# A change to a kernel

A Trainium2 kernel in raw Bass. Each change is traced through the code before it is run; then its result is given, and at the end why.

## The inputs

From the reference program:

~~~python
D_MODEL = 1024
BATCH = 1
SEQ = 512
DEPTH = 1
RET_HEADS = 4
RET_DK = 64
RET_DV = 128
RET_CHUNK = 128
NSA_HEADS = 8
NSA_GROUPS = 2
NSA_HPG = NSA_HEADS // NSA_GROUPS
NSA_DH = 64
CMP_LEN = 32
CMP_STRIDE = 16
CMP_HIDDEN = 128
SLC_LEN = 64
SLC_TOPK = 16
WIN = 512
NSA_QB = 64
D_FF = ((8 * D_MODEL + 3 * 256 - 1) // (3 * 256)) * 256
ROPE_THETA = 10000.0
EPS = 1e-6
NEG = -1e30
FORCE = 1e6
IN_SIZES = (RET_HEADS * RET_DK, RET_HEADS * RET_DK, RET_HEADS * RET_DV, RET_HEADS * RET_DV,
            NSA_HEADS * NSA_DH,
            NSA_GROUPS * NSA_DH, NSA_GROUPS * NSA_DH,
            NSA_GROUPS * NSA_DH, NSA_GROUPS * NSA_DH,
            NSA_GROUPS * NSA_DH, NSA_GROUPS * NSA_DH,
            3 * NSA_HEADS)
IN_COLS = sum(IN_SIZES)
IN_SPLITS = tuple(int(v) for v in np.cumsum(IN_SIZES)[:-1])
MIX_WIDTH = RET_HEADS * RET_DV + NSA_HEADS * NSA_DH
kernel_name = 'hybrid_retention_nsa_block'
_drawn_inputs = setup_inputs
def setup_inputs(seed: int = 0) -> dict:
    key = jax.random.key(seed)
    k = jax.random.split(key, 20)
    def nrm(kk, shape, s):
        return jax.random.normal(kk, shape, jnp.float32) * s
    L, D, DH = DEPTH, D_MODEL, NSA_DH
    return {
        'x': nrm(k[0], (BATCH, SEQ, D), 1.0),
        'c': nrm(k[1], (BATCH, D), 1.0),
        'ln_mix_g': 1.0 + nrm(k[2], (L, D), 0.02),
        'ln_ffn_g': 1.0 + nrm(k[3], (L, D), 0.02),
        'w_ada': nrm(k[4], (L, D, 6 * D), 0.5 * D ** -0.5),
        'b_ada': nrm(k[5], (L, 6 * D), 0.01),
        'w_in': nrm(k[6], (L, D, IN_COLS), D ** -0.5),
        'cmp_pe_k': nrm(k[7], (L, CMP_LEN, DH), 0.02),
        'cmp_w1_k': nrm(k[8], (L, CMP_LEN * DH, CMP_HIDDEN), (CMP_LEN * DH) ** -0.5),
        'cmp_w2_k': nrm(k[9], (L, CMP_HIDDEN, DH), CMP_HIDDEN ** -0.5),
        'cmp_pe_v': nrm(k[10], (L, CMP_LEN, DH), 0.02),
        'cmp_w1_v': nrm(k[11], (L, CMP_LEN * DH, CMP_HIDDEN), (CMP_LEN * DH) ** -0.5),
        'cmp_w2_v': nrm(k[12], (L, CMP_HIDDEN, DH), CMP_HIDDEN ** -0.5),
        'w_out': nrm(k[13], (L, MIX_WIDTH, D), MIX_WIDTH ** -0.5),
        'w_ff_gate': nrm(k[14], (L, D, D_FF), D ** -0.5),
        'w_ff_up': nrm(k[15], (L, D, D_FF), D ** -0.5),
        'w_ff_down': nrm(k[16], (L, D_FF, D), D_FF ** -0.5),
        'ln_final_g': 1.0 + nrm(k[17], (D,), 0.02),
    }
def setup_inputs(seed=0):
    import zlib
    import numpy as np
    out = dict(_drawn_inputs(seed))
    spreads = {}
    factors = {'ln_mix_g': 8.0,
     'ln_ffn_g': 8.0,
     'b_ada': 5.059,
     'cmp_pe_k': 8.0,
     'cmp_w1_k': 4.308,
     'cmp_w2_k': 4.128,
     'cmp_pe_v': 51.091,
     'ln_final_g': 8.009}
    for name, (base, spread) in spreads.items():
        noise = np.random.default_rng([zlib.crc32(name.encode()), seed]).standard_normal(out[name].shape)
        drawn = base * np.exp(spread * noise) if base else spread * noise
        out[name] = jnp.asarray(drawn.astype(out[name].dtype))
    for name, factor in factors.items():
        out[name] = (out[name] * factor).astype(out[name].dtype)
    return out
~~~

## The kernel

This version passes the check below. Parts that the changes do not touch are left out, as marked.

~~~python
from contextlib import ExitStack
import numpy as np
import concourse.bass as bass
from concourse import mybir
F32 = mybir.dt.float32
F32R = mybir.dt.float32r
ALU = mybir.AluOpType
ACT = mybir.ActivationFunctionType
AX = mybir.AxisListType
P = 128
T, D, DFF = 512, 1024, 2816
TT, KT, FT = T // P, D // P, DFF // P
# ... lines 13 to 19 left out
EPS = 1e-6
# ... lines 21 to 28 left out
CHUNKS = [(C_CMP, 512), (C_WIN, 280), (C_Q, 512), (C_RQK, 512), (C_RG, 512), (C_RV, 512)]
K_CMP, K_WIN, K_Q, K_RQK, K_RG, K_RV = range(6)
UPC = 4
# ... lines 32 to 39 left out
PIECES = [[(0, HALF), (HALF, D)]] * (TT - 1) + [[(0, HALF), (HALF, 768), (768, D)]]
# ... lines 41 to 60 left out
RAW = 7
EARLY = 8
ADA = [1, 0, 2, 4, 3, 5]
ADA_START = 16
# ... lines 65 to 67 left out
ADA_OPS = 2 * ADA_START
K_ID, K_MASK, K_ROPE, K_CMASK, K_VALID, K_CROPE = 0, 128, 256, 768, 896, 900
# ... lines 70 to 72 left out
def chunk_of(u):
    return (u % 2, u // 2) if u < 2 * UPC else divmod(u, UPC)
def stream():
    items = []
    for q in range(UPC):
        items += [("early", 4 * q + j) for j in range(4)] + [("w", 2 * q), ("w", 2 * q + 1)]
    a = ADA_START
    for u in range(2 * UPC - 1, UNITS):
        if u >= 2 * UPC:
            items.append(("w", u))
        if u < ADA_FFN:
            upto = min(ADA_LAST, ADA_START - (-(ADA_LAST - ADA_START) * (u - 2 * UPC + 1) // ADA_UNITS))
# ... lines 85 to 90 left out
def block_kernel(nc, x, c, ln_mix_g, ln_ffn_g, w_ada, b_ada, w_in, cmp_pe_k, cmp_w1_k, cmp_w2_k,
# ... lines 92 to 98 left out
    for kind, j in items:
        if kind == "w":
            last_w = j
        elif kind == "ada":
            ada_after.setdefault(last_w, []).append(j)
    def ada_ops(j):
        return 4 * (j // 2 + 1) if j < ADA_START else ADA_OPS + j - ADA_START + 1
    with ExitStack() as ctx:
        KB = 1024
        BASE = 16512
        def at(name, shape, dt, kb):
            return nc.alloc_sbuf_tensor_at(name, shape, dt, offset=BASE + int(kb * KB))
# ... lines 111 to 115 left out
        hTh = at("hTh", [P, KT, T], F32R, 0)
        hTl = at("hTl", [P, KT, T], F32R, 16)
        ga1 = at("ga1", [P, D], F32, 32)
        ga2 = at("ga2", [P, D], F32, 36)
        gfin = at("gfin", [P, D], F32, 40)
        acc2 = at("acc2", [P, D], F32, 40)
        pairsT = at("pairsT", [P, 2, NG, PAIRS], F32, 36)
        wh = at("wh", [P, SPLIT, D], F32R, 44)
        wl = at("wl", [P, SPLIT, D], F32R, 60)
        raw = at("raw", [P, RAW, D], F32, 76)
        acc = at("acc", [P, 2, D], F32, 104)
        cst = at("cst", [P, K_N], F32, 112)
        R = 122
        xT = at("xT", [P, KT, T], F32, R)
        early = at("early", [P, EARLY, D], F32, R + 16)
        xs = at("xs", [P, TT, D], F32, R + 54)
        hf = at("hf", [P, 2, T], F32, R + 70)
        junk = at("junk", [P, D], F32, R + 74)
# ... lines 134 to 149 left out
        mix = at("mix", [P, 2, D], F32, R + 66)
# ... lines 151 to 159 left out
        wxh = at("wxh", [P, OUT_TAIL, D], F32R, R + 16)
        wxl = at("wxl", [P, OUT_TAIL, D], F32R, R + 32)
        x1 = at("x1", [P, TT, D], F32, R)
        act = at("act", [P, FT, T], F32, R + 16)
        ah = at("ah", [P, SPLIT, T], F32R, R + 60)
        al = at("al", [P, SPLIT, T], F32R, R + 68)
        xb = at("xb", [P, 2, D], F32, R + 76)
        sg = at("sg", [P, 2, T], F32, R + 76)
        h2 = at("h2", [P, 2, 4, P], F32, 108)
        BD = small("BD", [P, NG, HPG * DH])
        w2 = small("w2", [P, 2, DH])
        identR = small("identR", [P, P], F32R)
# ... lines 172 to 178 stand in the diff
        crow = at("crow", [KT, P], F32, R + 53.25)
        ones = at("ones", [P, P], F32, R + 52.125)
        onesR = at("onesR", [P, P], F32R, R + 53.25)
        ssq = small("ssq", [P, TT])
        part = small("part", [P, 3])
        rstd = small("rstd", [P, TT])
        expo = small("expo", [P, TT])
        gates = small("gates", [P, TT, 3 * NH])
        rgt = small("rgt", [P, NH])
        mnc = small("mnc", [P, NH])
# ... lines 189 to 193 left out
        ident = cst[:, K_ID:K_ID + P]
# ... lines 195 to 200 left out
        ps = ctx.enter_context(nc.psum_tensor("ps", [P, 8, 512], F32))
# ... lines 202 to 205 left out
        rows_in, biases_in, ident_in, const_in, w1_in, w2_in = sem("rows_in"), sem("biases_in"), sem("ident_in"), sem("const_in"), sem("w1_in"), sem("w2_in")
        bias1_in, bias2_in = sem("bias1_in"), sem("bias2_in")
        gfin_in, decay_in = sem("gfin_in"), sem("decay_in")
        x_in = [sem(f"x_in{t}") for t in range(TT)]
        xagain_in = sem("xagain_in")
        out_done = [sem(f"out_done{t}") for t in range(TT)]
        w_hi, w_lo, w_lo2, unit_used, ada_used = sem("w_hi"), sem("w_lo"), sem("w_lo2"), sem("unit_used"), sem("ada_used")
        ones_set, rowsT, cols_ok, c_silu, mod_sum, mod_read = (sem(n) for n in ("ones_set", "rowsT", "cols_ok", "c_silu", "mod_sum", "mod_read"))
# ... lines 214 to 216 left out
        sq_done, xn_done, xT_ps, xT_ok, h_hi, h_lo = (sem(n) for n in ("sq_done", "xn_done", "xT_ps", "xT_ok", "h_hi", "h_lo"))
# ... lines 218 to 221 left out
        consts_r, var_ok, rstd_ok = sem("consts_r"), sem("var_ok"), sem("rstd_ok")
# ... lines 223 to 232 left out
        xn_done2 = sem("xn_done2")
# ... lines 234 to 237 left out
        def unit(u):
            if u < U0_OUT:
                ch, q = chunk_of(u)
                c0, n = CHUNKS[ch]
                k = 2 * q
                return (w_in[k * P:(k + 2) * P, c0:c0 + n].rearrange("(k p) n -> p k n", p=P),
# ... lines 244 to 275 left out
        def size(u):
            return 2 * CHUNKS[chunk_of(u)[0]][1] if u < U0_OUT else D
        @block.sync
        def _(sp):
            def refill(n):
                if n >= RAW:
                    kind, j = ring[n - RAW]
                    if kind == "w":
                        wait_low(sp, j)
                    else:
                        sp.wait_ge(ada_used, ada_ops(j))
                kind, j = ring[n]
                slot = n % RAW
                if kind == "w":
                    src, view = unit(j)
                    sp.dma_start(view(raw[:, slot, :]), src).then_inc(raw_in[slot], 16)
                else:
                    g, k = divmod(j, KT)
                    col = ADA[g] * D
                    sp.dma_start(raw[:, slot, :], w_ada[k * P:(k + 1) * P, col:col + D]).then_inc(raw_in[slot], 16)
            def load_early(j):
                if j >= EARLY:
                    sp.wait_ge(ada_used, ada_ops(j - EARLY))
                q, kh, i = j // 4, j // 2 % 2, j % 2
                col = ADA[i] * D + 2 * q * P
                sp.dma_start(early[:, j % EARLY, :].rearrange("p (k n) -> p k n", k=4),
                             w_ada[4 * kh * P:4 * (kh + 1) * P, col:col + 2 * P].rearrange("(k p) n -> p k n", p=P))\
# ... lines 303 to 315 stand in the diff
                    i = (j - 9) // 2
                    sp.dma_start(w1[:, i, :, :], (cmp_w1_k, cmp_w1_v)[i].rearrange("(j p) n -> p j n", p=P)).then_inc(w1_in, 16)
                if (kind, j) == ("w", 14):
                    sp.dma_start(masks[:, :], consts[:, K_N:K_N + T]).then_inc(masks_in, 16)
                if (kind, j) == ("w", U0_OUT):
                    sp.wait_ge(pairs_ps, 2 * NG)
                    sp.dma_start(decay[:, :, :], decays).then_inc(decay_in, 16)
                if (kind, j) == ("w", U0_GU + 34):
                    sp.wait_ge(mod_read, 10)
                    sp.dma_start(gfin[:, :], ln_final_g.partition_broadcast(P)).then_inc(gfin_in, 16)
                if (kind, j) == ("w", U0_GU - 1):
                    sp.wait_ge(st_ps, NG * STEPS)
                    sp.wait_ge(cs_ps, TT)
                    for t in range(TT):
                        sp.dma_start(x1[:, t, :], x[t * P:(t + 1) * P, :]).then_inc(xagain_in, 16)
                refill(ring.index((kind, j)))
            for t in range(TT):
                sp.wait_ge(y_ok, t + 1)
                sp.dma_start(out[t * P:(t + 1) * P, 0:HALF], xb[:, t % 2, 0:HALF]).then_inc(out_done[t], 16)
            for t in range(TT):
                sp.wait_ge(out_done[t], 32)
        @block.gpsimd
        def _(pool):
            pool.memset(rows[:, :], 0.0).then_inc(ones_set, 1)
# ... lines 340 to 343 left out
            for dst, src in ((24, b_ada[0:2 * D]), (40, b_ada[3 * D:5 * D])):
                v = src.rearrange("(r n) -> r n", n=P)
                pool.dma_start(rows[dst:dst + v.shape[0], :], v).then_inc(biases_in, 16)
            for dst, pe_ in ((56, cmp_pe_k), (72, cmp_pe_v)):
                pool.dma_start(rows[dst:dst + CL // 2, :].rearrange("j (l d) -> j l d", d=DH),
                               pe_.rearrange("(j l) d -> j l d", l=2)).then_inc(biases_in, 16)
            def low(u):
                slot, count = place[("w", u)]
                n = size(u)
                pool.wait_ge(raw_in[slot], count)
                pool.wait_ge(w_hi, u + 1)
                hi, lo = split(u, n)
                pool.tensor_tensor(lo, raw[:, slot, 0:n], hi.bitcast(F32), ALU.subtract).then_inc(w_lo2, 1)
            def power(n, buf):
                pool.wait_ge(var_ok, n)
# ... lines 359 to 366 stand in the diff
            pool.wait_ge(mod_read, 7)
            pool.memset(mcol[:, :, :], 0.0).then_inc(mcol_set, 1)
            for u in range(U0_OUT, UNITS):
                for i in {U0_OUT: (0, 1), U0_OUT + 2: (2,), U0_OUT + 4: (3,)}.get(u, ()):
                    power(N_RET + i, yss[:, :])
                if u == U0_GU + SPLIT:
                    for t in range(TT):
                        power(N_X1 + t, rstd[:, t:t + 1])
                low(u)
            for t in range(TT):
                power(N_X2 + t, rstd[:, t:t + 1])
        @block.scalar
        def _(a):
# ... lines 380 to 387 left out
            def high(u):
                slot, count = place[("w", u)]
                n = size(u)
                a.wait_ge(raw_in[slot], count)
                if U0_GU <= u < U0_GU + SPLIT:
                    wait_used(u - SPLIT - OUT_TAIL)
                elif u >= U0_GU or SPLIT <= u < U0_OUT + SPLIT:
                    wait_used(u - SPLIT)
                if U0_OUT <= u < U0_GU or u >= U0_DOWN:
                    a.wait_ge(w_scaled, u - U0_OUT + 1 if u < U0_GU else U_OUT + u - U0_DOWN + 1)
                a.activation(split(u, n)[0], raw[:, slot, 0:n], ACT.Copy).then_inc(w_hi, 1)
            a.wait_ge(ones_set, 1)
            for dst, src in ((8, ln_mix_g), (16, ln_ffn_g)):
                v = src.rearrange("(r n) -> r n", n=P)
                a.dma_start(rows[dst:dst + v.shape[0], :], v).then_inc(rows_in, 16)
            a.dma_start(w2[:, 0, :], cmp_w2_k).then_inc(w2_in, 16)
            a.dma_start(w2[:, 1, :], cmp_w2_v).then_inc(w2_in, 16)
            a.wait_ge(cT, 1)
            a.activation(cs[:, :], ps[:, 5, 0:KT], ACT.Silu).then_inc(c_silu, 1)
            for t in range(0, TT, 2):
                a.wait_ge(x_in[t], 16)
                if t:
                    a.wait_ge(sq_done, t // 2)
# ... lines 411 to 429 stand in the diff
                    a.wait_ge(h_lo, k - 1)
                a.activation(hf[:, k % 2, :], xT[:, k, :], ACT.Identity, bias=mods[:, 1, k:k + 1],
# ... lines 432 to 441 stand in the diff
                for t in tiles:
                    if ch == K_WIN:
                        a.wait_ge(unit_used, 2 * UPC)
                    elif t < TT - 1:
                        a.wait_ge(o_ps, (TT - 1) * max(ch - 1, 0) + t + 1)
                    else:
                        a.wait_ge(unit_used, max(UPC * (ch + 1), 2 * UPC - 1))
                    if ch in (K_Q, K_RQK):
                        a.wait_ge(roped, TT * (ch - 2) + t + 1)
                    if ch == K_CMP:
                        kv = ps[:, t, 0:2 * P].rearrange("p (b d) -> p b d", d=DH).unsqueeze(2).broadcast_to([P, 2 * NG, 2, DH])
                        a.activation(twice[:, t], kv, ACT.Copy)
                        a.activation(stage[:, t, 0:P], ps[:, t, 2 * P:3 * P], ACT.Copy)
                        ins = a.activation(V[:, t, 0, :, 0:DH], ps[:, t, 384:512].rearrange("p (g d) -> p g d", g=NG), ACT.Copy)
                    elif ch == K_Q:
                        ins = a.activation(stage[:, t, :], ps[:, t, :], ACT.Copy)
                    elif ch == K_WIN:
                        keys, rest = win_out(t)
                        a.activation(stage[:, t, P:2 * P], keys, ACT.Copy)
                        a.activation(V[:, t, 1, :, 0:DH], rest[:, 0:P].rearrange("p (g d) -> p g d", g=NG), ACT.Copy)
                        ins = a.activation(gates[:, t, :], rest[:, P:P + 3 * NH], ACT.Tanh, scale=0.5)
                    elif ch == K_RQK:
                        ins = a.activation(stage[:, t, :], ps[:, t, :], ACT.Copy)
                    elif ch == K_RG:
                        ins = a.activation(rg[:, t, :], ps[:, t, :], ACT.Tanh, scale=0.5)
                    else:
                        ins = a.activation(rv[:, t, :], ps[:, t, :], ACT.Copy)
                    ins.then_inc(proj_ev, 1)
            def pairs_copy(b):
# ... lines 471 to 473 left out
                for l in range(2):
                    rows_ = slice(l * DH, (l + 1) * DH)
                    ins = a.activation(pairsT[rows_, kv, g, 0:T // 2], src[rows_, :, l], ACT.Copy)
                ins.then_inc(pairs_ok, 1)
            def rot_high(n):
                a.wait_ge(rotT, n + 1)
                src = ps[:, 4 + n % 2, :]
                if n < 2:
                    ins = a.activation(KTh[:, n, :], src, ACT.Copy)
                elif n < 6:
                    t = n - 2
                    ins = a.activation(QTh[:, :, t * P:(t + 1) * P], src.rearrange("p (h q) -> p h q", h=HPG),
                                       ACT.Copy, scale=QSCALE)
                else:
                    t = n - 6
                    v = src.rearrange("p (h q) -> p h q", h=4)
                    a.activation(rqT[:, :, t * P:(t + 1) * P], v[:, 0:2], ACT.Copy)
                    ins = a.activation(rkT[:, :, t * P:(t + 1) * P], v[:, 2:4], ACT.Copy, scale=RDK ** -0.5)
                ins.then_inc(rot_hi, 1)
            a.wait_ge(const_in, 16)
            a.activation(maskR[:, :], cst[:, K_MASK:K_MASK + P], ACT.Copy).then_inc(consts_r, 1)
            a.wait_ge(ones_set, 2)
            a.activation(onesR[:, :], ones[:, :], ACT.Copy).then_inc(consts_r, 1)
            def key_high():
                a.wait_ge(kcT, 1)
                for g in range(NG):
                    ins = a.activation(KCh[:, g, :], ps[:, 7, 0:CP], ACT.Copy, scale=cst[:, K_GROUP + g:K_GROUP + g + 1])
                ins.then_inc(kcT_hi, 1)
            def cmp_exp(i):
                a.wait_ge(c_pre, i + 1)
                a.activation(pc[:, :, :], sc[:, :, :], ACT.Exp, scale=-1.0).then_inc(c_exp, 1)
            def cmp_copy(i):
                a.wait_ge(c_T, i + 1)
                a.activation(pcT[:, :, :], ps[:, 6, 0:2 * P].rearrange("p (g q) -> p g q", g=NG), ACT.Copy).then_inc(cT_ok, 1)
            def exp(n):
                for g in range(NG):
# ... lines 510 to 514 left out
                    a.activation(PT[:, n % 2, g, :], ps[:, g, :], ACT.Exp, scale=-1.0).then_inc(p_exp, 1)
            def mix_high(i):
                a.wait_ge(mixT_ps, i + 1)
                a.activation(hTh[:, :, i * P:(i + 1) * P], ps[:, 6:8, :].rearrange("p b (k q) -> p (b k) q", k=4),
                             ACT.Copy).then_inc(mix_hi, 1)
# ... lines 520 to 525 left out
            for v in range(U_IN):
                for ch in {7: [K_CMP], 8: [K_WIN], 12: [K_Q], 16: [K_RQK], 20: [K_RG]}.get(v, []):
                    evacuate(ch)
                if 2 * UPC <= v + 3 < U_IN:
                    high(v + 3)
# ... lines 531 to 534 left out
                if v == 15:
                    a.wait_ge(mlp1, 1)
                    hid = ps[:, 7, 0:2 * NG * CB].rearrange("p (i g n) -> p i g n", i=2, g=NG)
                    a.activation(pbias[:, :], hid[:, :, 0, CB - 1], ACT.Copy).then_inc(mlp1_bias, 1)
# ... lines 539 to 553 left out
            for n in range(SLOTS):
# ... lines 555 to 564 left out
                if n in OUT_AT:
                    high(U0_OUT + OUT_AT[n])
# ... lines 567 to 569 left out
            for u in range(U0_OUT + SPLIT, U0_GU + SPLIT):
                high(u)
            def x1_square(t):
                a.wait_ge(x1_ok, t + 1)
                a.activation(xb[:, t % 2, :], x1[:, t, :], ACT.Square, accum_out=ssq[:, t:t + 1]).then_inc(sq2, 1)
            def modulate(t):
# ... lines 576 to 578 left out
                for k in range(4):
                    ins = a.activation(h2[:, 1, k, :], ps[:, 2 * t + 1, k * P:(k + 1) * P], ACT.Identity,
                                       bias=mods[:, 3, 4 + k:5 + k], scale=mods[:, 2, 4 + k:5 + k])
                ins.then_inc(h2b_ok, 1)
                a.wait_ge(h2b_ok, t + 1)
                a.activation(hTh[:, 4:8, t * P:(t + 1) * P], h2[:, 1], ACT.Copy).then_inc(h2_hi, 1)
                a.wait_ge(h2_ok, t + 1)
                a.activation(hTh[:, 0:4, t * P:(t + 1) * P], h2[:, 0], ACT.Copy).then_inc(h2_hi, 1)
# ... lines 587 to 591 left out
            def a_high(f):
# ... lines 593 to 595 left out
                a.activation(ah[:, f % SPLIT, :], act[:, f, :], ACT.Copy).then_inc(a_hi, 1)
            for f in range(FT):
# ... lines 598 to 601 left out
                high(U0_GU + 2 * f + 4)
                high(U0_GU + 2 * f + 5)
                if 2 <= f < 2 + SPLIT:
                    a_high(f - 2)
            for f in range(SPLIT, FT):
                a_high(f)
                high(U0_DOWN + f)
            def finish(t):
                a.wait_ge(y_scaled, piece_count(t, len(PIECES[t]) - 1))
                a.wait_ge(rstd_ok, N_X2 + t)
                a.activation(xb[:, t % 2, HALF:D], xb[:, t % 2, HALF:D], ACT.Copy, scale=rstd[:, t:t + 1]).then_inc(y_high, 1)
                a.wait_ge(y_high, t + 1)
                a.dma_start(out[t * P:(t + 1) * P, HALF:D], xb[:, t % 2, HALF:D]).then_inc(out_done[t], 16)
            for t in range(TT):
                for n, (c0, c1) in enumerate(PIECES[t]):
                    a.wait_ge(x2_ok, piece_count(t, n))
                    if t and n == 0:
                        a.wait_ge(var_ok, N_X2 + t - 1)
                    a.activation(sqj[:, c0 % HALF:c0 % HALF + c1 - c0], x1[:, t, c0:c1], ACT.Square, accum_out=part[:, n:n + 1]).then_inc(sq3, 1)
# ... lines 621 to 624 left out
        def _(v_):
# ... lines 626 to 631 left out
            def low(u):
                n = size(u)
                hi, lo = split(u, n)
                d.wait_ge(w_hi, u + 1)
                d.tensor_tensor(lo, raw[:, place[("w", u)][0], 0:n], hi.bitcast(F32), ALU.subtract).then_inc(w_lo, 1)
            def ada_early(q, ops):
                for k in ops:
                    kh, kk = divmod(k, 4)
                    j = 4 * q + 2 * kh
                    for i in range(2):
                        d.wait_ge(early_in[(j + i) % EARLY], 16 * ((j + i) // EARLY + 1))
                    dst = acc[:, :, 2 * q * P:2 * (q + 1) * P]
                    src = early[:, j % EARLY:j % EARLY + 2, 2 * kk * P:2 * (kk + 1) * P]
                    if k == 0:
                        d.tensor_scalar(dst, src, cs[:, k:k + 1], None, ALU.mult).then_inc(ada_used, 1)
                    else:
                        d.wait_ge(ada_used, KT * q + k)
                        d.scalar_tensor_tensor(dst, src, cs[:, k:k + 1], dst, ALU.mult, ALU.add).then_inc(ada_used, 1)
            def ada(j):
# ... lines 651 to 658 left out
                if k == 0:
                    d.tensor_scalar(dst, raw[:, slot, :], cs[:, k:k + 1], None, ALU.mult).then_inc(ada_used, 1)
                else:
                    d.wait_ge(ada_used, ada_ops(j) - 1)
                    d.scalar_tensor_tensor(dst, raw[:, slot, :], cs[:, k:k + 1], dst, ALU.mult, ALU.add).then_inc(ada_used, 1)
            def mod_columns(n, i, c0, k0, k1, b_off, g_off):
                d.wait_ge(mod_sum, n)
                dst = mods[:, i, k0:k1]
                add = d.tensor_tensor(dst, ps[:, 7, c0:c0 + k1 - k0], cols[:, b_off + k0:b_off + k1], ALU.add)
                if g_off is None:
# ... lines 669 to 704 stand in the diff
                if q < UPC - 1:
                    ada_early(q + 1, range(2, 3))
                h_low(2 * q + 1)
                if q < UPC - 1:
                    ada_early(q + 1, range(3, KT))
            def scale_unit(u):
                slot, count = place[("w", u)]
                ga = ga1 if u < U0_GU else ga2
                if u == U0_OUT:
                    d.wait_ge(mod_read, 6)
                if u == U0_DOWN:
                    d.wait_ge(mod_read, 10)
                d.wait_ge(raw_in[slot], count)
                d.tensor_tensor(raw[:, slot, :], raw[:, slot, :], ga[:, :], ALU.mult).then_inc(w_scaled, 1)
            def rotate(src, table, n, dst, view=lambda x: x, parts=P):
# ... lines 720 to 724 left out
                d.tensor_tensor(a0, src, cos, ALU.mult)
                d.tensor_tensor(a1[:, :, 0:32], src[:, :, 32:64], s0, ALU.mult)
                then(d.tensor_tensor(a1[:, :, 32:64], src[:, :, 0:32], s1, ALU.mult))
                return d.tensor_tensor(dst, view(a0), view(a1), ALU.add)
# ... lines 729 to 745 left out
            def rot_low(n):
# ... lines 747 to 751 left out
                else:
                    t = n - 2
                    ins = d.scalar_tensor_tensor(QTl[:, :, t * P:(t + 1) * P], src.rearrange("p (h q) -> p h q", h=HPG), QSCALE,
                                                 QTh[:, :, t * P:(t + 1) * P].bitcast(F32), ALU.mult, ALU.subtract)
# ... lines 756 to 769 left out
            def row_min(x, h):
# ... lines 771 to 773 left out
                c0 = h * w % T if i < 2 else 0
                for g in range(NG):
                    sp_ = ps[:, 4 + g, c0:c0 + w]
                    ins = d.tensor_tensor_reduce(out=sp_, in0=sp_, in1=masks[:, T - w:T], scale=1.0, scalar=3e38, op0=ALU.add, op1=ALU.min,
                                                 accum_out=mcol[:, x % 2, g * DH + h:g * DH + h + 1])
                ins.then_inc(mx_min, 1)
            def max_rows(x):
                d.wait_ge(mx_T, x + 1)
                d.tensor_tensor(MB[:, x % 2], ps[:, 4, 0:P].unsqueeze(1).broadcast_to([P, HPG, P]),
                                cst[:, K_SEL:K_SEL + HPG].unsqueeze(2).broadcast_to([P, HPG, P]), ALU.mult).then_inc(mb_ok, 1)
            def heads_view(ap, n=NH):
                return ap.rearrange("p (h x) -> p h x", h=n)
            def add_branch(x):
# ... lines 787 to 791 left out
                then(d.tensor_tensor(rgt[:, :], rgt[:, :], gates[:, i, (b + 1) * NH:(b + 2) * NH], ALU.mult))
                if x:
                    d.wait_ge(b_mix, x)
                d.tensor_tensor(tmpo[:, :].rearrange("p (g h e) -> p g h e", g=NG, e=DH), o[:, :, :, 0:DH],
                                r.unsqueeze(3).broadcast_to([P, NG, HPG, DH]), ALU.mult).then_inc(o_read, 1)
            def mix_branch(x):
# ... lines 798 to 801 left out
                d.tensor_tensor(y, y, tmpo[:, :], ALU.add).then_inc(b_mix, 1)
                d.wait_ge(b_mix, x + 1)
            def cmp_scores(i):
                d.wait_ge(cs_ps, i + 1)
                for g in range(NG):
                    ins = d.tensor_tensor(sc[:, g * HPG:(g + 1) * HPG, :],
                                          ps[:, 6, 0:2 * P].rearrange("p (h g n) -> p g h n", h=HPG, g=NG)[:, g],
                                          cmask[:, i, :].unsqueeze(1).broadcast_to([P, HPG, CP]), ALU.add)
# ... lines 810 to 812 left out
            def cmp_gates(i):
                d.wait_ge(gates_ok, 1)
                d.wait_ge(c_exp, i + 1)
                then(d.tensor_reduce(mnc[:, :], pc[:, :, :], AX.X, ALU.add))
# ... lines 817 to 820 left out
            def cmp_out(i):
# ... lines 822 to 824 left out
                d.tensor_tensor(heads_view(mix[:, i % 2, 512:1024]), heads_view(ps[:, 7, :]),
                                mnc[:, :].unsqueeze(2).broadcast_to([P, NH, DH]), ALU.mult).then_inc(c_mix, 1)
            def ret_decay(i, p):
# ... lines 828 to 832 left out
                c0 = p * P if i == 0 else 0
                w = (i + 1) * P
                d.tensor_tensor(ats(i, p)[:, :, 0:i + 1], ps[:, 4:6, c0:c0 + w].rearrange("p a (j q) -> p a j q", q=P),
                                decay[:, 2 * p:2 * p + 2, (TT - 1 - i) * P:T].rearrange("p a (j q) -> p a j q", q=P),
                                ALU.mult).then_inc(r_dec, 1)
            def ret_var(i):
                d.wait_ge(r_sq, i + 1)
                d.tensor_scalar(yss[:, :], yss[:, :], 1.0 / RDV, EPS, ALU.mult, ALU.add).then_inc(var_ok, 1)
            def ret_norm(i):
# ... lines 842 to 844 left out
                d.scalar_tensor_tensor(mix[:, i % 2, 0:512], tmpo[:, :], 0.5, rg[:, i, :], ALU.mult, ALU.mult).then_inc(r_norm, 1)
                d.wait_ge(r_norm, i + 1)
            def mix_low(i):
                d.wait_ge(mix_hi, i + 1)
                d.tensor_tensor(hTl[:, :, i * P:(i + 1) * P], ps[:, 6:8, :].rearrange("p b (k q) -> p (b k) q", k=4),
                                hTh[:, :, i * P:(i + 1) * P].bitcast(F32), ALU.subtract).then_inc(mix_lo, 1)
            def gate_out(t):
                d.wait_ge(proj_ev, TT * K_RG + t + 1)
                d.scalar_tensor_tensor(rg[:, t, :], rg[:, t, :], 1.0, ps[:, t, :], ALU.add, ALU.mult).then_inc(rg_ok, 1)
# ... lines 854 to 860 left out
            for v in range(U_IN):
# ... lines 862 to 872 left out
                if v == 17:
                    mod_columns(7, 2, 32, 0, KT, 48, 16).then_inc(mod_read, 1)
                if v == 19:
                    mod_columns(8, 3, 40, 0, KT, 40, None).then_inc(mod_read, 1)
# ... lines 877 to 881 left out
                if v == 9:
                    d.wait_ge(proj_ev, TT * (K_WIN + 1))
                    d.tensor_scalar(gates[:, :, :], gates[:, :, :], 0.5, 0.5, ALU.mult, ALU.add).then_inc(gates_ok, 1)
# ... lines 885 to 944 left out
            def residual(t):
                d.wait_ge(d_ps, t + 1)
                d.wait_ge(xagain_in, 16 * TT)
                d.tensor_tensor(x1[:, t, :], ps[:, 2 * t:2 * t + 2, :].rearrange("p b n -> p (b n)"), x1[:, t, :], ALU.add).then_inc(x1_ok, 1)
            def variance(t):
                d.wait_ge(sq2, t + 1)
                d.tensor_scalar(rstd[:, t:t + 1], ssq[:, t:t + 1], 1.0 / D, EPS, ALU.mult, ALU.add).then_inc(var_ok, 1)
            def normed(t):
                d.wait_ge(rstd_ok, N_X1 + t)
                d.tensor_scalar(xb[:, t % 2, :], x1[:, t, :], rstd[:, t:t + 1], None, ALU.mult).then_inc(xb_ok, 1)
            def modulate(t):
# ... lines 956 to 958 left out
                for k in range(4):
                    ins = d.tensor_scalar(h2[:, 0, k, :], ps[:, 2 * t, k * P:(k + 1) * P], mods[:, 2, k:k + 1], mods[:, 3, k:k + 1],
                                          ALU.mult, ALU.add)
                ins.then_inc(h2_ok, 1)
            def h2_low(t):
                for b in (1, 0):
                    ks = slice(4 * b, 4 * b + 4)
# ... lines 966 to 968 left out
                    d.tensor_tensor(hTl[:, ks, t * P:(t + 1) * P], h2[:, b], hTh[:, ks, t * P:(t + 1) * P].bitcast(F32),
# ... lines 970 to 987 left out
            for f in range(FT):
                d.wait_ge(sg_ok, f + 1)
                d.wait_ge(up_ps, f + 1)
                d.tensor_tensor(act[:, f, :], ps[:, 2 * (f % 2) + 1, :], sg[:, f % 2, :], ALU.mult).then_inc(act_ok, 1)
# ... lines 992 to 1008 left out
            def take(t, n):
                c0, c1 = PIECES[t][n]
                d.wait_ge(y_ps, 2 * t + c0 // HALF + 1)
                d.tensor_tensor(x1[:, t, c0:c1], ps[:, 2 * t + c0 // HALF, c0 % HALF:c0 % HALF + c1 - c0], x1[:, t, c0:c1],
                                ALU.add).then_inc(x2_ok, 1)
            def scale_final(t, n):
                c0, c1 = PIECES[t][n]
# ... lines 1016 to 1018 left out
                d.tensor_tensor(xb[:, t % 2, c0:c1], x1[:, t, c0:c1], gfin[:, c0:c1], ALU.mult).then_inc(y_scaled, 1)
            def variance_final(t, n):
                d.wait_ge(sq3, piece_count(t, n))
                v = rstd[:, t:t + 1]
                if n == 0:
                    return d.tensor_scalar(v, part[:, 0:1], 1.0 / D, EPS, ALU.mult, ALU.add)
                return d.scalar_tensor_tensor(v, part[:, n:n + 1], 1.0 / D, v, ALU.mult, ALU.add)
            def finish(t):
                d.wait_ge(rstd_ok, N_X2 + t)
                d.wait_ge(y_scaled, piece_count(t, 0))
                d.tensor_scalar(xb[:, t % 2, 0:HALF], xb[:, t % 2, 0:HALF], rstd[:, t:t + 1], None, ALU.mult).then_inc(y_ok, 1)
            for t in range(TT):
# ... lines 1031 to 1042 left out
                variance_final(t, last).then_inc(var_ok, 1)
            finish(TT - 1)
        @block.tensor
        def _(pe):
            mm = pe.matmul
            def product(o, ah_, al_, bh_, bl_, first, last):
                mm(o, ah_, bh_, start=first, stop=False)
                mm(o, ah_, bl_, start=False, stop=False)
                return mm(o, al_, bh_, start=False, stop=last)
            pe.wait_ge(ident_in, 16)
            pe.wait_ge(c_in, 16)
            pe.transpose(ps[:, 5, 0:KT], crow[:, :], ident[0:KT, 0:KT]).then_inc(cT, 1)
            pe.wait_ge(rows_in, 16 * 2)
            pe.wait_ge(biases_in, 16 * 4)
            pe.transpose(ps[:, 4, 0:P], rows[:, :], ident).then_inc(rowsT, 1)
            def sum_columns(i, c0, ks):
                for n, k in enumerate(ks):
                    ins = mm(ps[:, 7, c0 + n:c0 + n + 1], acc[:, i, k * P:(k + 1) * P], ones[:, 0:1], start=True, stop=True)
                return ins
            def modulation(q):
                pe.wait_ge(ada_used, KT * (q + 1))
                if q:
                    pe.wait_ge(mod_read, q)
# ... lines 1066 to 1081 stand in the diff
                mm(ps[:, bank, :], ones[:, :], src[:, half * 512:(half + 1) * 512], start=True, stop=True).then_inc(mod_sum, 1)
            def pairs_transposes(b):
                if b:
                    pe.wait_ge(pairs_ok, b)
                for t in range(TT):
                    if b == 0:
                        pe.wait_ge(proj_ev, 2 * TT)
                    src = twice[:, t, b].rearrange("p l d -> p (l d)")
                    ins = pe.transpose(ps[:, 6, t * P:(t + 1) * P], src, ident)
                ins.then_inc(pairs_ps, 1)
            def rot_transposes(n):
# ... lines 1093 to 1095 left out
                if n < 2:
                    pe.wait_ge(roped, TT)
                    for t in range(TT):
                        ins = pe.transpose(ps[:, 4 + n, t * P:(t + 1) * P], rot[:, t, n * P:(n + 1) * P], ident)
                else:
                    t = (n - 2) % 4
                    pe.wait_ge(roped, (TT if n < 6 else 2 * TT) + t + 1)
                    for h in range(4):
                        ins = pe.transpose(ps[:, 4 + n % 2, h * P:(h + 1) * P], rot[:, t, h * P:(h + 1) * P], ident)
                ins.then_inc(rotT, 1)
            issued = {"pair": 0, "block": 0, "decay": 0}
            def maxima_free():
                for kind, s_ in (("pair", mx_min), ("block", mb_ok), ("decay", r_dec)):
                    if issued[kind]:
                        pe.wait_ge(s_, issued[kind])
            def pair(x, h):
                i, b = divmod(x, 2)
                w = (i + 1) * P
                c0 = h * w % T if i < 2 else 0
# ... lines 1115 to 1117 left out
                for g in range(NG):
                    r_ = slice(g * DH, (g + 1) * DH)
                    ins = mm(ps[:, 4 + g, c0:c0 + w], QTh[r_, h, i * P:(i + 1) * P], KTh[r_, b, 0:w], start=True, stop=True)
                ins.then_inc(mx_ps, 1)
            def max_transpose(x):
                maxima_free()
                issued["block"] += 1
                pe.transpose(ps[:, 4, 0:P], mcol[:, x % 2, :], ident).then_inc(mx_T, 1)
            def scores(n):
# ... lines 1127 to 1133 left out
                groups = [slice(g * DH, (g + 1) * DH) for g in range(NG)]
                ks, qs = slice(j * P, (j + 1) * P), slice(i * P, (i + 1) * P)
# ... lines 1136 to 1165 left out
            def cmp_scores(i):
# ... lines 1167 to 1172 left out
                qs = slice(i * P, (i + 1) * P)
                for h in range(HPG):
                    ins = product(ps[:, 6, h * NG * CP:(h + 1) * NG * CP], QTh[:, h, qs], QTl[:, h, qs],
                                  KCh[:, :, :].rearrange("p g n -> p (g n)"), KCl[:, :, :].rearrange("p g n -> p (g n)"), True, True)
                ins.then_inc(cs_ps, 1)
            def cmp_transposes(i):
                pe.wait_ge(c_exp, i + 1)
                for g in range(NG):
                    ins = pe.transpose(ps[:, 6, g * P:(g + 1) * P], pc[:, g * HPG:(g + 1) * HPG, :], ident)
# ... lines 1182 to 1193 left out
            def ret_scores(i, p):
# ... lines 1195 to 1197 left out
                c0 = p * P if i == 0 else 0
                for j in range(i + 1):
                    for a_ in range(2):
                        r_ = slice(a_ * RDK, (a_ + 1) * RDK)
                        ins = mm(ps[:, 4 + a_, c0 + j * P:c0 + (j + 1) * P], rkT[r_, p, j * P:(j + 1) * P],
# ... lines 1203 to 1217 left out
            def mix_transposes(i):
                pe.wait_ge(b_mix, 2 * (i + 1))
                pe.wait_ge(r_norm, i + 1)
                if i < TT - 1:
                    pe.wait_ge(c_mix, i + 2)
                    pe.wait_ge(cT_ok, i + 2)
                for k in range(KT):
                    ins = pe.transpose(ps[:, 6 + k // 4, (k % 4) * P:(k % 4 + 1) * P], mix[:, i % 2, k * P:(k + 1) * P], ident)
                ins.then_inc(mixT_ps, 1)
            for v in range(U_IN):
                ch, q = chunk_of(v)
# ... lines 1229 to 1240 stand in the diff
                        max_transpose(0)
                    if v == 21 and t == 2:
                        max_transpose(1)
                    if v == 22 and t == 2:
                        pair(2, 2)
                        pair(2, 3)
                    if v == 23 and t == 2:
                        pair(3, 0)
                        pair(3, 1)
                    if ch >= K_Q and q == 0:
# ... lines 1251 to 1253 left out
                    for kk in range(2):
                        k = 2 * q + kk
                        if ch == 0 and t == 0:
                            pe.wait_ge(h_lo, k + 1)
                        tok = slice(t * P, (t + 1) * P)
                        if ch != K_WIN:
                            ins = product(ps[:, t, 0:n], hTh[:, k, tok], hTl[:, k, tok], bh[:, kk, :], bl[:, kk, :], k == 0, k == KT - 1)
                        elif t < TT - 1:
                            ins = product(ps[:, 4 + t, 0:n], hTh[:, k, tok], hTl[:, k, tok], bh[:, kk, :], bl[:, kk, :],
                                          k == 0, t == 2 and k == KT - 1)
                        else:
                            for o, c in zip(win_out(t), (slice(0, P), slice(P, n))):
                                ins = product(o, hTh[:, k, tok], hTl[:, k, tok], bh[:, kk, c], bl[:, kk, c], False, k == KT - 1)
                    if q == UPC - 1 and t < TT - 1 and ch != K_WIN:
# ... lines 1268 to 1273 left out
                if v == 10:
                    pe.wait_ge(mod_read, 4)
                    sum_rows(2, 0)
                if v == 11:
                    pe.wait_ge(mod_read, 5)
                    sum_rows(2, 1)
                if v == 16:
                    pe.wait_ge(ada_used, ada_ops(4 * KT - 1))
                    sum_columns(1, 32, range(KT)).then_inc(mod_sum, 1)
                if v == 14:
# ... lines 1284 to 1286 left out
                    pe.wait_ge(mod_read, 6)
# ... lines 1288 to 1300 left out
                if v == 18:
                    pe.wait_ge(mod_read, 7)
                    pe.wait_ge(ada_used, ada_ops(5 * KT - 1))
                    sum_columns(0, 40, range(KT)).then_inc(mod_sum, 1)
                if v == 19:
                    pe.wait_ge(kc_rot, 1)
                    pe.wait_ge(mod_read, 8)
                    pe.transpose(ps[:, 7, 0:CP], kcr[:, :], ident[0:CP, 0:CP]).then_inc(kcT, 1)
# ... lines 1309 to 1350 left out
            def two_halves(t, u, stat, first, last, half=None):
                hi, lo = split(u, D)
# ... lines 1353 to 1356 left out
            def out_unit(t, k):
                tok = slice(t * P, (t + 1) * P)
# ... lines 1359 to 1412 left out
            for f in range(2, FT):
# ... lines 1414 to 1418 left out
                if f == 12:
                    pe.wait_ge(mod_read, 9)
                    sum_rows(5, 1, bank=5)
            for f in range(FT - DOWN_TAIL):
                wait_low(pe, U0_DOWN + f)
                pe.wait_ge(a_lo, f + 1)
                for t in range(TT) if f else (2, 3, 0, 1):
                    if f == 0 and t < 2:
                        pe.wait_ge(act_ok, FT - 1 + t)
                    tok = slice(t * P, (t + 1) * P)
# ... lines 1429 to 1432 left out
            for t in range(TT):
                tok = slice(t * P, (t + 1) * P)
# ... lines 1435 to 1489 left out
~~~

## The check

Each version is built for the chip and then run in the instruction-level simulator with its race detector on. The run must end, and the outputs must be finite and agree with the reference within bounds. A version can fail by a data race, a semaphore race, a deadlock, NaN or inf, wrong values, a read of memory that it has not written, or a refusal by the build. The simulator fills memory that was never written with NaN and refuses most reads of bytes that still belong to an earlier tile.

## Change 1, to the kernel above

~~~diff
--- before.py
+++ after.py
@@ -172,7 +172,7 @@
         maskR = small("maskR", [P, P], F32R)
         KCh = small("KCh", [P, NG, CP], F32R)
         KCl = small("KCl", [P, NG, CP], F32R)
-        rows = at("rows", [P, P], F32, 108)
+        rows = at("rows", [P, P], F32, 36)
         cols = small("cols", [P, 88])
         cs = small("cs", [P, KT])
         mods = small("mods", [P, 4, KT])
@@ -303,13 +303,14 @@
                   .then_inc(early_in[j % EARLY], 16)
             sp.dma_start(crow[:, :], c.rearrange("(r n) -> r n", n=P)).then_inc(c_in, 16)
             sp.dma_start(cst[:, 0:P], consts[:, 0:P]).then_inc(ident_in, 16)
-            for t in range(TT):
-                sp.dma_start(xs[:, t, :], x[t * P:(t + 1) * P, :]).then_inc(x_in[t], 16)
             for kind, j in items:
                 if kind == "early":
                     load_early(j)
                     continue
-                if (kind, j) == ("w", 2):
+                if (kind, j) == ("w", 0):
+                    for t in range(TT):
+                        sp.dma_start(xs[:, t, :], x[t * P:(t + 1) * P, :]).then_inc(x_in[t], 16)
+                if (kind, j) == ("w", 2 * UPC):
                     sp.dma_start(cst[:, P:K_N], consts[:, P:K_N]).then_inc(const_in, 16)
                 if kind == "w" and j in (9, 11):
                     sp.wait_ge(ada_used, ADA_OPS)
@@ -359,8 +360,8 @@
                 pool.tensor_tensor(buf, buf, expo[:, 0:buf.shape[1]], ALU.pow).then_inc(rstd_ok, 1)
             pool.wait_ge(ones_set, 4)
             power(N_X, rstd[:, :])
+            pool.wait_ge(ada_used, ADA_OPS)
             pool.dma_start(ga1[:, :], b_ada[2 * D:3 * D].partition_broadcast(P)).then_inc(bias1_in, 16)
-            pool.wait_ge(ada_used, ADA_OPS)
             pool.memset(V[:, :, :, :, DH:DE], 1.0).then_inc(v_ones, 1)
             pool.wait_ge(mlp1, 1)
             pool.dma_start(ga2[:, :], b_ada[5 * D:6 * D].partition_broadcast(P)).then_inc(bias2_in, 16)
@@ -411,19 +412,16 @@
                 a.activation(junk[:, :], xs[:, t, :], ACT.Square, accum_out=ssq[:, t:t + 1]).then_inc(sq_done, 1)
             a.wait_ge(ident_in, 16)
             a.activation(identR[:, :], ident, ACT.Copy).then_inc(consts_r, 1)
+            high(0)
             a.wait_ge(rstd_ok, N_X)
-            for t in (2, 3):
-                a.activation(xs[:, t, :], xs[:, t, :], ACT.Copy, scale=rstd[:, t:t + 1]).then_inc(xn_done2, 1)
+            for t, c0, c1 in ((2, 0, 2 * P), (3, 0, 2 * P), (2, 2 * P, D)):
+                a.activation(xs[:, t, c0:c1], xs[:, t, c0:c1], ACT.Copy, scale=rstd[:, t:t + 1]).then_inc(xn_done2, 1)
             def x_copy(k):
                 a.wait_ge(xT_ps, k + 1)
-                a.activation(xT[:, k, :], ps[:, k % 4, :], ACT.Copy).then_inc(xT_ok, 1)
-            for k in range(4):
-                x_copy(k)
-            high(0)
-            high(1)
-            x_copy(4)
-            x_copy(5)
+                a.activation(xT[:, k, :], ps[:, 4 + k % 3, :], ACT.Copy).then_inc(xT_ok, 1)
             for k in range(KT):
+                if k < 2:
+                    x_copy(k)
                 a.wait_ge(mod_read, k // 2 + 1)
                 a.wait_ge(xT_ok, k + 1)
                 if k >= 2:
@@ -432,10 +430,16 @@
                              scale=mods[:, 0, k:k + 1]).then_inc(h_full, 1)
                 a.wait_ge(h_full, k + 1)
                 a.activation(hTh[:, k, :], hf[:, k % 2, :], ACT.Copy).then_inc(h_hi, 1)
+                if k == 0:
+                    high(1)
                 if k == 1:
+                    for n in range(2, 6):
+                        x_copy(n)
+                    high(2)
+                    high(3)
                     x_copy(6)
                     x_copy(7)
-                if k % 2 and k < KT - 1:
+                if k in (3, 5):
                     high(k + 1)
                     high(k + 2)
             def evacuate(ch, tiles=range(TT)):
@@ -669,36 +673,49 @@
                     return add
                 then(add)
                 return d.tensor_tensor(dst, dst, cols[:, g_off + k0:g_off + k1], ALU.mult)
-            for t in range(1, TT, 2):
+            def x_square(t):
                 d.wait_ge(x_in[t], 16)
                 then(d.tensor_tensor_reduce(out=hf[:, :, :].rearrange("p a b -> p (a b)"), in0=xs[:, t, :], in1=xs[:, t, :], scale=1.0,
                                             scalar=0.0, op0=ALU.mult, op1=ALU.add, accum_out=ssq[:, t:t + 1]))
-            d.wait_ge(sq_done, TT // 2)
-            d.tensor_scalar(rstd[:, :], ssq[:, :], 1.0 / D, EPS, ALU.mult, ALU.add).then_inc(var_ok, 1)
+            def modulation(q):
+                mod_columns(q + 1, 0, 4 * q, 2 * q, 2 * q + 2, 32, 8)
+                mod_columns(q + 1, 1, 4 * q + 2, 2 * q, 2 * q + 2, 24, None).then_inc(mod_read, 1)
+            d.wait_ge(c_silu, 1)
+            ada_early(0, range(KT))
             d.wait_ge(rowsT, 1)
             d.tensor_copy(cols[:, :], ps[:, 4, 0:88]).then_inc(cols_ok, 1)
             d.wait_ge(cols_ok, 1)
             for i in (0, 2):
                 off = 32 if i == 0 else 48
                 then(d.tensor_scalar(cols[:, off:off + KT], cols[:, off:off + KT], 1.0, None, ALU.add))
+            x_square(1)
+            modulation(0)
+            x_square(3)
+            d.wait_ge(sq_done, TT // 2)
+            d.tensor_scalar(rstd[:, :], ssq[:, :], 1.0 / D, EPS, ALU.mult, ALU.add).then_inc(var_ok, 1)
             d.wait_ge(rstd_ok, N_X)
-            for t in range(TT // 2):
-                d.tensor_scalar(xs[:, t, :], xs[:, t, :], rstd[:, t:t + 1], None, ALU.mult).then_inc(xn_done, 1)
+            for t, c0, c1 in ((0, 0, 2 * P), (1, 0, 2 * P), (0, 2 * P, D), (1, 2 * P, D), (3, 2 * P, D)):
+                if (t, c0) == (3, 2 * P):
+                    d.wait_ge(xn_done2, 2)
+                d.tensor_scalar(xs[:, t, c0:c1], xs[:, t, c0:c1], rstd[:, t:t + 1], None, ALU.mult).then_inc(xn_done, 1)
             def mod_rows(n, ga, half, bank=7):
                 d.wait_ge(mod_sum, n)
                 d.wait_ge(bias1_in if ga is ga1 else bias2_in, 16)
                 h = ga[:, half * 512:(half + 1) * 512]
                 d.tensor_tensor(h, ps[:, bank, :], h, ALU.add).then_inc(mod_read, 1)
-            d.wait_ge(c_silu, 1)
             def h_low(k):
                 d.wait_ge(h_hi, k + 1)
                 d.tensor_tensor(hTl[:, k, :], hf[:, k % 2, :], hTh[:, k, :].bitcast(F32), ALU.subtract).then_inc(h_lo, 1)
-            ada_early(0, range(KT))
-            for q in range(UPC):
+            low(0)
+            h_low(0)
+            low(1)
+            ada_early(1, range(1))
+            h_low(1)
+            ada_early(1, range(1, KT))
+            for q in range(1, UPC):
                 low(2 * q)
                 low(2 * q + 1)
-                mod_columns(q + 1, 0, 4 * q, 2 * q, 2 * q + 2, 32, 8)
-                mod_columns(q + 1, 1, 4 * q + 2, 2 * q, 2 * q + 2, 24, None).then_inc(mod_read, 1)
+                modulation(q)
                 if q < UPC - 1:
                     ada_early(q + 1, range(2))
                 h_low(2 * q)
@@ -1066,16 +1083,23 @@
                 sum_columns(0, 4 * q, (2 * q, 2 * q + 1))
                 sum_columns(1, 4 * q + 2, (2 * q, 2 * q + 1)).then_inc(mod_sum, 1)
             pe.wait_ge(ones_set, 2)
-            for k in range(KT):
-                if k == 6:
-                    modulation(0)
-                if k >= 4:
-                    pe.wait_ge(xT_ok, k - 3)
+            modulation(0)
+            def x_transposes(k):
+                if k == 0:
+                    pe.wait_ge(cols_ok, 1)
+                    pe.wait_ge(c_silu, 1)
+                if k == 2:
+                    pe.wait_ge(xn_done, 5)
+                    pe.wait_ge(xn_done2, 3)
+                if k >= 3:
+                    pe.wait_ge(xT_ok, k - 2)
                 for t in range(TT):
                     if k == 0:
                         pe.wait_ge(xn_done if t < 2 else xn_done2, t % 2 + 1)
-                    ins = pe.transpose(ps[:, k % 4, t * P:(t + 1) * P], xs[:, t, k * P:(k + 1) * P], ident)
+                    ins = pe.transpose(ps[:, 4 + k % 3, t * P:(t + 1) * P], xs[:, t, k * P:(k + 1) * P], ident)
                 ins.then_inc(xT_ps, 1)
+            for k in range(4):
+                x_transposes(k)
             def sum_rows(g, half, bank=7):
                 pe.wait_ge(ada_used, ada_ops(KT * (g + 1) - 1))
                 src = acc2 if g == 5 else acc[:, g % 2, :]
@@ -1229,12 +1253,16 @@
                 n = CHUNKS[ch][1]
                 wait_low(pe, v)
                 if v == 1:
-                    pe.wait_ge(cols_ok, 1)
-                    pe.wait_ge(c_silu, 1)
+                    pe.wait_ge(xT_ok, KT)
                 bh, bl = (w.rearrange("p (k n) -> p k n", k=2) for w in split(v, 2 * n))
-                for t in range(TT):
-                    if v == 0 and t == 2:
-                        pe.wait_ge(xT_ok, KT)
+                for kk in range(2) if v == 0 else ():
+                    pe.wait_ge(h_lo, kk + 1)
+                    for t in range(TT):
+                        tok = slice(t * P, (t + 1) * P)
+                        ins = product(ps[:, t, 0:n], hTh[:, kk, tok], hTl[:, kk, tok], bh[:, kk, :], bl[:, kk, :], kk == 0, False)
+                    x_transposes(4 + 2 * kk)
+                    x_transposes(5 + 2 * kk)
+                for t in range(TT) if v else ():
                     if v < 2 * UPC - 2 and ch == K_WIN and t == 0:
                         modulation(q + 1)
                     if v == 20 and t == 3:
~~~

### Trace

1. Hunks in order.
   - `rows` moves from offset 108 to 36 (512 bytes).
   - SP: the four `x` loads move behind early 0..3, just before `w0`. The `cst[:, P:K_N]` load moves from `w2` to `w8`.
   - Pool: the `ga1` load moves behind `ada_used >= ADA_OPS`.
   - Scalar: `high(0)` comes earlier. The `xs` scaling is cut into column pieces counted on `xn_done2`. `x_copy` reads bank `4 + k % 3`. The copies and `high` calls are interleaved into the `k` loop.
   - Vector: `ada_early(0)` and `modulation(0)` come before the variance. There are five `xn_done` pieces, and the first `low`/`h_low` calls are peeled out.
   - PE: `modulation(0)` comes first. `x_transposes` uses banks 4, 5, 6, with k=0..3 before the unit loop and 4..7 inside v=0. v=0 becomes kk-major, and v=1 waits for `xT_ok` 8.

2. Is `rows` safe at 36? `acc` is 8 KiB at 104..112, so the old `rows` at 108 lay under `acc[:, 1]`. `ada_early(0)` now writes `acc` before `rowsT` is waited for, but `rows` has left that range. The new bytes 36..36.5 lie under `ga2` and `pairsT`. The `ga2` load follows `mlp1`. The bytes of `pairsT` that `rows` shares are written by `pairs_copy`, whose source comes from PE transposes issued long after the `rows` transpose. `hTl` ends at 32 and `ga1` spans 32..36. There is no overlap in time.

3. Do the split `xs` pieces cover each read? Transposes k=0,1 read columns 0:256. They wait for `xn_done` 1 and 2 (t=0,1 heads) and `xn_done2` 1 and 2 (t=2,3 heads). k=2 waits for `xn_done` 5 (tails of 0, 1, 3 included) and `xn_done2` 3 (tail of 2). Every tile is scaled over 0:1024 exactly once. Squares precede scaling: `var_ok` follows `sq_done` 2 and both `x_square` calls, and `rstd_ok` follows `var_ok`.

4. `x_square(3)` writes `hf` after `mod_read` has reached 1. Could Scalar already be writing `hf` for k=0? Scalar also waits for `xT_ok` 1, which needs `xT_ps`, `xn_done`, `rstd_ok`, and so `var_ok`, issued behind the awaited `x_square(3)`. Ordered.

5. PSUM banks.
   - Bank 4 held the `rows` transpose read by `tensor_copy(cols...)`; k=0 waits for `cols_ok` 1.
   - Bank 5 held `cT`, read by Silu; k=0 waits for `c_silu` 1.
   - k=2 takes bank 6, which no printed earlier line uses.
   - k=3 takes bank 4 and waits for `xT_ok` 1 (copy 0). k=4 takes bank 5 with `xT_ok` 2. k=5 takes bank 6 with 3, k=6 bank 4 with 4, and k=7 bank 5 with 5. Each count frees exactly the bank being reused.
   - v=0 products go to banks 0..3, which the transposes no longer touch.
   - v=1 puts K_WIN into 4..6 behind `xT_ok` 8, so all Scalar reads there are over.
   - The Trainium skill calls for a guard per bank between engines, and these waits give it.

6. Accumulation bits: in v=0 each bank 0..3 gets `first` at kk=0 only, and nothing closes until k=7. The transposes between go to other banks, so they clear no open group. By the skill's PSUM page `first_mm` clears only its own bank. K_WIN still begins with `k == 0` on 4..6 after the last transpose. The mapping of `win_out` is left out, and no hunk alters it.

7. Does the interleaving lock up? Start: PE `modulation(0)` needs `ada_used` 8. Vector supplies it from `c_silu` and early 0..3, which SP loads with no wait. Vector `modulation(0)` gives `mod_read` 1. PE k=3 needs `xT_ok` 1; Scalar issues `x_copy(0)` first in its loop. `high(0)` needs only `w0`.

8. Unit 0: PE needs low(0) and `h_lo` 1. Scalar k=0 raises `h_hi` to 1, and Vector does `low(0)`, `h_low(0)`. PE k=4 needs `xT_ok` 2. Scalar passes `high(1)`, whose load is unconditional, then copies 1. Copies 2..5 need `xT_ps` 6: k=4 is issued after the kk=0 products, and k=5 waits for `xT_ok` 3, given by copy 2. So copy 4 and copy 5 can proceed. For kk=1, `h_lo` 2 needs low(1) (`w_hi` 2), one op on early 4,5 (loaded without wait), and `h_hi` 2, raised before copies 2..5. Transposes 6 and 7 need 4 and 5, both reached. Copies 6 and 7 sit behind `high(2)`, `high(3)`; w2 and w3 load freely behind early 4..7.

9. Next trips: v=1 waits for `xT_ok` 8, and Scalar reaches this before k=2's `mod_read` 2. PE `modulation(1)` needs `ada_used` 16, complete after `ada_early(1, range(1, KT))`. Vector then does low(2), low(3) with `w_hi` 4, already issued at k=1, and gives `mod_read` 2. At k=3, `high(4)` and `high(5)` need units 0 and 1 used; both depend only on k=0,1 of h. Early 8..11 wait for 4 and 8 ops. Early 12..15 wait for 12 and 16, satisfied before w6. At k=5, `high(6)` and `high(7)` need units 2 and 3, which need `h_lo` 4. w7 reuses slot 0 after low(0). No cycle.

10. Is the `unit_used` increment for v=0 attached properly? Its line is left out. The outer `ins` still names the last product, because `x_transposes` has its own local `ins`. That product is the last reader of unit 0.

11. `hf` reuse: k=2 waits for `h_lo` 1, k=3 for 2, as before. `acc` columns 256:512 written by `ada_early(1)` are apart from 0:256 read by `modulation(0)`.

12. The `cst` tail: Scalar waits for `const_in` after its k loop. SP issues it before `refill` of w8, and its predecessor w7 needs only low(0) and loaded earlies. `ga1` after `ADA_OPS` = 32: Vector reaches 32 without Pool's help, and `mod_rows` waits for `bias1_in`. The V memset keeps its place behind 32 ops, whose last ones follow `h_low(5)`, hence all of `xT_ok`, hence all `xs` reads.

13. The riskiest new access is the PE's transposes inside v=0 rewriting banks 4..6 while Scalar copies them. `pe.wait_ge(xT_ok, k - 2)` closes that, and `xT_ok` KT closes v=1. No printed line leaves a race, cycle or uncovered read. The remaining doubt lies in the left-out buffers and `win_out`. The forecast is that the version passes.

Verdict before the run: it passes the check (chance of passing: 85 in 100).

### Result

The version passed the check. It also gave the right result on a Trainium2 chip.

## Why change 1 passed

A near version failed with a data race:

~~~text
RaceCondition: Single-core race (core 0)
WRITE(acc_59) without proper synchronization with prior op WRITE(rows_107) that updates rows_in to 16, but this WRITE only waited on rows_in >= 0. The prior op is SDMA packets on HWDGE queue of Activation (qActDynamicHW) engines 0,1,2,3,4,5,6,7 (#0 on engine 0).
Prior Instruction I-709 : ACT DMACopy wait:S[ones_set]>=1 out=[dt.float32@rows_107_set+1024:[[128, 8], [1, 128]]] in=[dt.float32@in_ln_mix_g_set:[[128, 8], [1, 128]]] queue=qActDynamicHW mode=Copy oob_is_err=True cce_op=AluOpType.bypass single_packet=False ant_dge_precooked=True  update:S[rows_in]+=16
[cut]
~~~

From that version to this one:

~~~diff
--- before.py
+++ after.py
@@ -173,5 +173,5 @@
         KCh = small("KCh", [P, NG, CP], F32R)
         KCl = small("KCl", [P, NG, CP], F32R)
-        rows = at("rows", [P, P], F32, 108)
+        rows = at("rows", [P, P], F32, 36)
         cols = small("cols", [P, 88])
         cs = small("cs", [P, KT])
~~~

The riskiest edit pulls `ada_early(0, range(KT))` ahead of `d.wait_ge(rowsT, 1)`. In the passing kernel that wait stood first. PE transposes `rows` only after `rows_in` 32 and `biases_in` 64, so the wait put every `acc` write after both the loads into `rows` and the PE's read of it.

The code's addresses decide the case. `acc` covers 104 to 112 KiB, with `acc[:, 1]` at 108. The first early operation writes columns 0:256 of both rows of `acc`, so it covers 108 to 109 KiB, where the old `rows` filled 108 to 108.5. The near version kept 108. Its message names exactly this pair: WRITE(acc_59) against the Activation queue's DMA into rows_107, having "only waited on rows_in >= 0". The rule, as the message shows it, is that a write overlapping the write of a DMA on the Activation queue needs a wait that covers the DMA's completion.

`rows = at("rows", [P, P], F32, 36)` removes the overlap. Its new neighbours come later. Pool loads `ga2` after `ada_used` 32, an operation Vector issues behind its `rowsT` wait. The bytes of `pairsT` that `rows` shares are filled from PE transposes issued after the one that read `rows`.

The reused banks 4 to 6 are held by `cols_ok`, `c_silu` and `pe.wait_ge(xT_ok, k - 2)`.

The trace in hindsight. The forecast was right. Step 2 decided it: it saw that `ada_early(0)` now writes `acc` before the `rowsT` wait and that `rows` has left those bytes. Steps 5 and 7 to 9 close the bank reuse and the cycles with counts that recount correctly. One phrase in step 12 is false: Vector does not reach 32 "without Pool's help", because it waits for `rstd_ok`, which Pool's `power(N_X, rstd[:, :])` gives. Pool issues that ahead of its `ada_used` wait, so there is still no cycle.

Step 2 rests the `ga2` order on `mlp1`, whose increment is left out; the printed `ada_used` wait of 32 already gives that order. Steps 6 and 10 leaned on left-out lines for `win_out` and the `unit_used` increment. The passing check and the right result on the chip settle both doubts for this version. Step 13 ranked the bank reuse as the riskiest access, whereas the near version's run shows the `rows` overlap to be one that really failed.

To carry over. When a write is moved ahead of a semaphore wait in a kernel with fixed addresses, list every buffer that shares its bytes and check whether that wait was what ordered their DMA loads and reads.
